# A change to a kernel

A Trainium2 kernel in Tile. Each change is traced through the code before it is run; then its result is given, and at the end why.

## The inputs

From the reference program:

~~~python
D_MODEL = 1024
BATCH = 1
SEQ = 512
DEPTH = 1
DEC_BATCH = 8
DEC_SEQ = 1
PAST_LEN = 4096
PAGE_SIZE = 128
GM_WIDTH = D_MODEL
GM_GROUPS = 4
GM_GROUP_DIM = GM_WIDTH // GM_GROUPS
GM_CHUNK = 128
RET_HEADS = 4
RET_DK = D_MODEL // RET_HEADS
RET_DV = 2 * RET_DK
RET_QK = RET_HEADS * RET_DK
RET_V = RET_HEADS * RET_DV
RET_CHUNK = 128
ROPE_BASE = 10000.0
D_FF = 4 * D_MODEL
EPS = 1e-6
IN_WIDTH = 2 * GM_WIDTH + 2 * RET_QK + 2 * RET_V + 2 * D_MODEL
SPLITS = [GM_WIDTH, 2 * GM_WIDTH, 2 * GM_WIDTH + RET_QK, 2 * GM_WIDTH + 2 * RET_QK,
          2 * GM_WIDTH + 2 * RET_QK + RET_V, 2 * GM_WIDTH + 2 * RET_QK + 2 * RET_V]
kernel_name = "hybrid_gmlp_retention_decoder_step"
_first_inputs = setup_inputs
_narrow_inputs = setup_inputs
~~~

The reference program's inputs, by name, type and shape:

~~~text
x_prompt: float32 [1, 512, 1024]
x_sample: float32 [8, 1, 1024]
state_ret: float32 [1, 8, 4, 256, 512]
norm_mix_g: float32 [1, 1024]
w_in: float32 [1, 1024, 10240]
b_gate: float32 [1, 2048]
gm_ln_g: float32 [1, 1024]
gm_ln_b: float32 [1, 1024]
gm_w_s: float32 [1, 4, 128, 128]
gm_b_s: float32 [1, 4, 128]
w_proj_gm: float32 [1, 1024, 1024]
w_proj_ret: float32 [1, 2048, 1024]
w_out: float32 [1, 1024, 1024]
norm_ffn_g: float32 [1, 1024]
w_up: float32 [1, 1024, 4096]
w_down: float32 [1, 4096, 1024]
norm_final_g: float32 [1024]
~~~

## The kernel

This version passes the check below. Parts that the changes do not touch are left out, as marked.

~~~python
from contextlib import ExitStack
import numpy as np
import concourse.bass as bass
import concourse.tile as tile
from concourse import mybir
from concourse._compat import with_exitstack
F32 = mybir.dt.float32
R = mybir.dt.float32r
AF = mybir.ActivationFunctionType
ALU = mybir.AluOpType
PSUM = bass.MemoryType.PSUM
DRAM = bass.MemoryType.DRAM
P = 128
DM = 1024
SEQ = 512
NS = 8
HC = 260
NH = 4
DK = 256
DV = 512
FF = 4096
EPS = 1e-6
PAST = 4096
N_WARM = 22
LA = 4
PRODS = ("1", "2", "4", "6", "5", "7", "3")
STEPS = ((4, 1, 1, 1), (2, 2, 2, 1), (2, 2, 3, 0))
PLAIN = (("a", 0, 0), ("b", 0, 128), ("c", 4, 0), ("d", 4, 128))
WHERE = {**{q: (k, c) for q, k, c in PLAIN}, "1": (0, 0), "2": (4, 0), "4": (4, 128), "7": ("s", 0), "5": ("s", 1), "6": ("s", 2), "3": ("s", 3)}
OPERAND = {"1": 0, "2": 2, "3": 3, "5": 4, "7": 5, "6": 6, "4": 7}
BANK = {"1": "A", "6": "A", "7": "A", "5": "B", "3": "B", "2": "C", "4": "D"}
NC = 8
GAPS = ((7, 7, 1, 12, 9), (7, 4, 5, 3, 4), (7, 3, 3, 5, 11), (8, 5, 14, 4, 7))
U0, V0, Q0, K0, VR0, GR0, GA0, GB0 = 0, 1024, 2048, 3072, 4096, 6144, 8192, 9216
def f32(ap):
    return ap.bitcast(F32)
def ffn_order():
    for q in "abcd":
# ... lines 39 to 51 left out
def ccols(c):
    return c // 2, (c % 2) * 128
@with_exitstack
def trunk_kernel(ctx: ExitStack, tc: tile.TileContext, t: dict, o: dict):
    nc = tc.nc
    V, S, PE, G = nc.vector, nc.scalar, nc.tensor, nc.gpsimd
    gam = [1.0 - 2.0 ** (-5.0 - h) for h in range(NH)]
    base = ctx.enter_context(tc.tile_pool(name="base", bufs=1))
    ps_mm = ctx.enter_context(tc.tile_pool(name="ps_mm", bufs=2, space=PSUM))
    psx = ExitStack()
    ps_s = psx.enter_context(tc.tile_pool(name="ps_s", bufs=1, space=PSUM))
    ps_x = psx.enter_context(tc.tile_pool(name="ps_x", bufs=2, space=PSUM))
    dram = ctx.enter_context(tc.tile_pool(name="dram", bufs=1, space=DRAM))
    h1_d = dram.tile([8, P, 2 * HC], F32, name="h1_d")
    gb_d = dram.tile([8, P, 2 * HC], F32, name="gb_d")
    row_d = [dram.tile([NS, 1024], F32, name=f"row_d{h}") for h in range(NH)]
    w_in = t["w_in"][0]
    tasks, done = [], set()
    def advance(T):
        try:
            w = next(T[0])
            T[1] = 1 if w is None else w
            return True
        except StopIteration:
            return False
    def spawn(g, now=True):
        T = [g, 1]
        if not now or advance(T):
            tasks.append(T)
    def micro():
        for T in list(tasks):
            if isinstance(T[1], int):
                T[1] -= 1
                if T[1] > 0:
                    continue
            elif not T[1]():
                continue
            if not advance(T):
                tasks.remove(T)
    def has(*keys):
        return lambda: all(k in done for k in keys)
    def until(*keys):
        n = 0
        while not has(*keys)():
            micro()
            n += 1
            assert n < 2000, [k for k in keys if k not in done]
    blocks, halves, sums_of = [], [], set()
    def add_block(src, uses):
        blocks.append(src)
        halves.extend((len(blocks) - 1, k0, c0, label) for label, k0, c0 in uses)
    def add_run(w, c, n, label, i0=0):
        for i in range(0, n, 2):
            add_block(w[:, c + 128 * i:c + 128 * (i + 2)],
                      [(f"{label}{i0 + i + j}", 4 * kh, 128 * j) for j in range(2) for kh in range(2)])
    def add_seven(src, label):
        sums_of.add(len(blocks))
        halves.extend((len(blocks), *WHERE[q], f"{label}_{q}") for q in PRODS)
        blocks.append(src)
    def add_pb(h):
        for i in range(2):
            add_block(t["w_proj_ret"][0][DV * h:DV * (h + 1), 512 * i:512 * (i + 1)],
                      [(f"pb{h}_{4 * i + j}", 0, 128 * j) for j in range(4)])
    def build_stream():
# ... lines 116 to 124 left out
        for h in range(NH):
            add_run(w_in, K0 + DK * h, 2, f"k{h}_")
            add_run(w_in, Q0 + DK * h, 2, f"q{h}_")
            add_run(w_in, VR0 + DV * h, 4, f"vr{h}_")
            add_run(w_in, GR0 + DV * h, 2, f"gr{h}_")
            if h:
                add_pb(h - 1)
            add_run(w_in, GR0 + DV * h + 256, 2, f"gr{h}_", 2)
        add_run(w_in, GB0, 8, "gb")
        add_pb(NH - 1)
# ... lines 135 to 152 left out
    for b, k0, _, _ in halves:
        reads[b] += k0 != "s"
    nth, count = [], [0] * len(blocks)
    for b, _, _, _ in halves:
        nth.append(count[b])
        count[b] += 1
    st = {"part": 0, "split": 0, "use": 0, "sums": 0, "wpool": lambda i: (base, LA + 1)}
    def load_to(n, need=0):
        while st["part"] < min(n, 4 * len(blocks)):
            i, part = divmod(st["part"], 4)
            src = blocks[i]
            kt = src.shape[0] // P
            if part == 0:
                if i >= 3 and reads[i - 3]:
                    assert i > need, i
                    return
                raw_t[i] = base.tile([P, kt, src.shape[1]], F32, tag="raw", bufs=3, name="raw")
            ks = slice(kt * part // 4, kt * (part + 1) // 4)
            nc.sync.dma_start(out=raw_t[i][:, ks], in_=src.rearrange("(k p) c -> p k c", p=P)[:, ks])
            st["part"] += 1
    def sums(b):
        while st["sums"]:
            yield
        st["sums"] = 4
        raw = raw_t[b]
        q11, q12, q21, q22 = (raw[:, k:k + 4, c:c + 128] for c in (0, 128) for k in (0, 4))
        z = sum_t[b] = st["stile"]()
        yield
        for i, x, y in ((1, q21, q22), (2, z[:, 1], q11), (0, q21, q11), (3, z[:, 2], q12)):
# ... lines 182 to 185 left out
    def split(i):
        b, k0, c0, _ = halves[i]
        load_to(4 * (b + 1), b)
        if b in sums_of and b not in sum_t:
            sum_t[b] = None
            spawn(sums(b), now=False)
        pool, bufs = st["wpool"](i)
        wh = pool.tile([P, 4, 128], R, tag="wh", bufs=bufs, name="wh")
        wl = pool.tile([P, 4, 128], R, tag="wl", bufs=bufs, name="wl")
# ... lines 195 to 202 left out
        reads[b] -= k0 != "s"
        st["sums"] -= k0 == "s"
        wt[i] = (wh, wl)
    def split_to(n):
        while st["split"] <= min(n, len(halves) - 1):
            spawn(split(st["split"]))
            st["split"] += 1
    def take(label):
        i = st["use"]
        assert halves[i][3] == label, (halves[i], label)
        split_to(i + LA)
        b, j = halves[i][0], nth[i]
        load_to(4 * (b + 2) + (-(-4 * j // (count[b] - 1)) if j else 0))
        while i not in wt:
            micro()
        st["use"] += 1
        return wt.pop(i)
    def prod(ps, w2, j, k, x2, hhs, first, last):
        (wh, wl), (xh_, xl_) = w2, x2
        for q, (w, x) in enumerate(((wh, xh_), (wh, xl_), (wl, xh_))):
            for hh in hhs:
                PE.matmul(ps[:, hh, :HC], lhsT=w[:, j, :], rhs=x[:, k, hh, :],
                          start=(first and q == 0), stop=(last and q == 2))
    def half(ps, label, x2, k0, first, last, need=None):
        w2 = take(label)
        for j in range(4):
            micro()
            if need is not None:
                until((need, k0 + j))
            prod(ps, w2, j, k0 + j, x2, (0, 1), first and j == 0, last and j == 3)
    def mm_tile():
        return ps_mm.tile([P, 2, 512], F32, tag="mm", name="mm")
    def x_tile():
        return ps_x.tile([P, 4, 128], F32, tag="x", name="xps")
    def item(label, x2, need=None, ps=None):
        ps = mm_tile() if ps is None else ps
        half(ps, label, x2, 0, True, False, need)
        half(ps, label, x2, 4, False, True, need)
        return ps
    def tmp():
        return base.tile([P, 2, HC], F32, tag="tmp", bufs=4, name="tmp")
    def tmp4():
        r = base.tile([P, 2 * HC], F32, tag="m4", bufs=2, name="tmp4")
        return r[:, :512].rearrange("p (a b) -> p a b", a=4)
    def hilo(oh, ol, src):
        S.activation(out=oh, in_=src, func=AF.Copy)
        yield
        V.tensor_tensor(out=ol, in0=src, in1=f32(oh), op=ALU.subtract)
    def flat(z):
        return z.rearrange("p h c -> p (h c)")
    def hs8(z):
        return z.rearrange("p (h s) -> p h s", h=2)
    def halves_of(pt):
        return pt.rearrange("p (h a) b -> p h (a b)", h=2)
    gm = ExitStack()
    xp = ExitStack()
    xpool = xp.enter_context(tc.tile_pool(name="xpool", bufs=1, side="right"))
    gpool = gm.enter_context(tc.tile_pool(name="gpool", bufs=1))
    ident = base.tile([P, P], F32, name="ident")
    xT = gpool.tile([P, 8, 2, HC], F32, tag="gu", name="xT")
    vec = base.tile([P, 40], F32, name="vec")
    src0 = blocks[0].rearrange("(k p) c -> p k c", p=P)
    raw0 = raw_t[0] = base.tile([P, 8, 256], F32, tag="raw", bufs=3, name="raw")
    st["part"] = 4
    def x_in(a, b):
        nc.sync.dma_start(out=xT[:, a:b], in_=t["xT"][:, a:b])
    def w_in0(a, b):
        nc.sync.dma_start(out=raw0[:, a:b], in_=src0[:, a:b])
# ... lines 271 to 282 left out
    ones = base.tile([P, P], F32, name="ones")
    V.memset(ones, 1.0)
    warm = ones.bitcast(mybir.dt.bfloat16)
    neghalf = base.tile([P, 8], F32, name="neghalf")
    G.memset(neghalf, -0.5)
    S.activation(out=neghalf, in_=neghalf, func=AF.Copy)
    ps_w = ps_s.tile([P, 2, 512], F32, tag="st", name="ps_w")
    for i in range(N_WARM):
        PE.matmul(ps_w[:, i % 2, :256], lhsT=warm[:, :P], rhs=warm, start=True, stop=True)
    xh = xpool.tile([P, 8, 2, HC], R, name="xh")
    xl = xpool.tile([P, 8, 2, HC], R, name="xl")
    X = (xh, xl)
    fw = [(base.tile([P, 4, 128], R, tag="wh", bufs=LA + 1, name="wh"),
           base.tile([P, 4, 128], R, tag="wl", bufs=LA + 1, name="wl")) for _ in range(4)]
    st["split"] = st["use"] = 4
    reads[0] = 0
    def first_split(k0, n):
        for j in range(2):
            wh, wl = fw[2 * (k0 // 4) + j]
            ks = slice(k0 % 4, k0 % 4 + n)
            src = raw0[:, k0:k0 + n, 128 * j:128 * (j + 1)]
            S.activation(out=wh[:, ks], in_=src, func=AF.Copy)
            V.tensor_tensor(out=wl[:, ks], in0=src, in1=f32(wh[:, ks]), op=ALU.subtract)
# ... lines 306 to 313 left out
    cbig = base.tile([P, 544], F32, name="cbig")
# ... lines 315 to 319 left out
    sel = base.tile([P, 8], R, name="sel")
    cosr = xpool.tile([P, 2, HC], F32, name="cosr")
    sinr = xpool.tile([P, 2, HC], F32, name="sinr")
    nc.scalar.dma_start(out=cosr, in_=t["c_cos"])
    nc.scalar.dma_start(out=sinr, in_=t["c_sin"])
    def rsqrt_mean(dst, src, scale, n=P):
        V.tensor_scalar(out=dst, in0=src, scalar1=scale, scalar2=EPS, op0=ALU.mult, op1=ALU.add)
        G.tensor_tensor(out=dst, in0=dst, in1=neghalf[:n, :dst.shape[-1]], op=ALU.pow)
    def bcast_rows(rs, out, lag, banks):
        dg = base.tile([P, 2 * HC], F32, tag="m4", bufs=2, name="dg")
        for c in range(4):
            V.tensor_scalar(out=dg[:, 128 * c:128 * (c + 1)], in0=ident, scalar1=rs[:, c:c + 1], scalar2=None,
                            op0=ALU.mult)
        V.tensor_scalar(out=dg[:NS, 512:520], in0=ident[:NS, :NS], scalar1=rs[:NS, 4:5], scalar2=None, op0=ALU.mult)
        yield lag
        pa, pb = banks()
# ... lines 336 to 340 left out
    rb = base.tile([P, 2, HC], F32, tag="rb", name="rb")
    def x_banks():
        return [x_tile().rearrange("p a b -> p (a b)") for _ in range(2)]
    rst = base.tile([P, 5], F32, name="rst")
    def token_rsqrt(pool, sq, key, lag, banks):
        rs = rst
        sqs = pool.tile([P, 8], F32, name="sqs")
        V.memset(rs, 1.0)
        V.tensor_copy(out=hs8(sqs), in_=sq[:, :, 256:HC])
        yield lag[0]
        pt, _ = banks()
# ... lines 352 to 355 left out
        yield
        V.tensor_copy(out=rs[:, 0:4], in_=pt[:, 0:4])
        V.tensor_copy(out=rs[:NS, 4:5], in_=pt[:NS, 4:5])
        rsqrt_mean(rs, rs, 1.0 / DM)
        yield lag[1]
        yield from bcast_rows(rs, rb, lag[2], banks)
        done.add(key)
    def x_norm():
        sq = gpool.tile([P, 2, HC], F32, tag="sw", name="xsq")
        for k in range(8):
            z = sq if k == 0 else tmp()
            S.activation(out=z, in_=xT[:, k], func=AF.Square)
            if k:
                yield 2
                V.tensor_tensor(out=sq, in0=sq, in1=z, op=ALU.add)
        yield from token_rsqrt(gpool, sq, "rb", (4, 2, 3), x_banks)
        yield 9
        V.tensor_tensor(out=cosr, in0=cosr, in1=rb, op=ALU.mult)
        V.tensor_tensor(out=sinr, in0=sinr, in1=rb, op=ALU.mult)
        S.activation(out=sel, in_=cbig[:, 536:544], func=AF.Copy)
        V.tensor_tensor(out=kd, in0=kd, in1=rst[:, 0:4].unsqueeze(1).to_broadcast([P, NH, 4]), op=ALU.mult)
    def scaled(ps):
        z = tmp()
        V.tensor_tensor(out=z, in0=ps[:, :, :HC], in1=rb, op=ALU.mult)
        return z
    smpv = gpool.tile([P, 8, 8], F32, name="smpv")
    lngb = gpool.tile([P, 2, DM], F32, tag="ln", name="lngb")
    lng, lnb = lngb[:, 0], lngb[:, 1]
    bsb = gpool.tile([P, 4, 128], F32, tag="bsb", name="bsb")
    w00 = gpool.tile([P, 4], F32, name="w00")
    ws2 = gpool.tile([P, 4, 2, 128], R, tag="ws2", name="ws2")
    GM = {}
    def ws_prep():
        yield has("rb")
        nc.scalar.dma_start(out=lng, in_=t["gm_ln_g"][0:1, :].to_broadcast([P, DM]))
        nc.scalar.dma_start(out=lnb, in_=t["gm_ln_b"][0:1, :].to_broadcast([P, DM]))
# ... lines 392 to 394 left out
        wsn = flat(gpool.tile([P, 2, HC], F32, tag="sw", name="wsn"))[:, :512].rearrange("p (g i) -> p g i", g=4)
# ... lines 396 to 403 left out
    def v_task(m, ps):
        if m < 2:
            z = gpool.tile([P, 2, 2, HC], F32, tag="xg", bufs=2, name="vraw")[:, 0]
            S.copy(out=z, in_=ps[:, :, :HC])
        yield has("rb")
        if m == 0:
            GM["vtok"] = gpool.tile([P, 4, DM], F32, tag="vtok", name="vtok")
        if m < 2:
            V.tensor_tensor(out=z, in0=z, in1=rb, op=ALU.mult)
        else:
            z = scaled(ps)
        yield
        S.activation(out=z, in_=z, func=AF.Gelu_apprx_tanh)
        yield 3
        V.tensor_copy(out=hs8(smpv[:, m, :]), in_=z[:, :, 256:HC])
        pt = x_tile()
        for c in range(4):
            hh, off = ccols(c)
            PE.transpose(pt[:, c, :], z[:, hh, off:off + 128], ident)
        yield
        (S.copy if m % 2 else V.tensor_copy)(out=GM["vtok"][:, :, 128 * m:128 * (m + 1)], in_=pt)
        done.add(("v", m))
    spawn(x_norm(), now=False)
    ps0, ps1 = mm_tile(), mm_tile()
    for k in range(8):
        micro()
        for m, ps in ((0, ps0), (1, ps1)):
            prod(ps, fw[2 * (k // 4) + m], k % 4, k, X, (0, 1), k == 0, k == 7)
        if k == 3:
            split_to(4)
    spawn(v_task(0, ps0))
    spawn(v_task(1, ps1))
    spawn(ws_prep(), now=False)
    for m in range(2, 8):
        ps = item(f"v{m}", X, ps=ps_s.tile([P, 2, 512], F32, tag="st", name="ps_v2") if m == 2 else None)
        spawn(v_task(m, ps))
    vnh = gpool.tile([P, 4, DM], R, tag="vnh", name="vnh")
    vnl = gpool.tile([P, 4, DM], R, tag="vnl", name="vnl")
    gu = gpool.tile([P, 8, 2, HC], F32, tag="gu", name="gu")
    al = gpool.tile([P, 8, 2, HC], R, name="al")
    mixs = gpool.tile([P, 8, 8], F32, name="mixs")
    mv = gpool.tile([P, 5, 2], F32, name="mv")
    gvs = gpool.tile([NS, DM], F32, tag="vs", name="gvs")
    def ln(src, c, n):
        junk = gpool.tile([P, 2, 2, HC], F32, tag="xg", bufs=2, name="junkl").rearrange("p a h c -> p (a h c)")[:n, :DM]
        mu, rs = mv[:n, c, 0:1], mv[:n, c, 1:2]
        S.activation(out=junk, in_=src, func=AF.Copy, accum_out=mu)
        yield
        V.tensor_scalar(out=mu, in0=mu, scalar1=-1.0 / DM, scalar2=None, op0=ALU.mult)
        yield
        S.activation(out=junk, in_=src, func=AF.Square, bias=mu, accum_out=rs)
        V.scalar_tensor_tensor(out=src, in0=src, scalar=mu, in1=lng[:n], op0=ALU.add, op1=ALU.mult)
        yield 5
        rsqrt_mean(rs, rs, 1.0 / DM, n)
        yield 3
        V.scalar_tensor_tensor(out=src, in0=src, scalar=rs, in1=lnb[:n], op0=ALU.mult, op1=ALU.add)
        yield
        if c < 4:
            yield from hilo(vnh[:, c, :], vnl[:, c, :], src)
            done.add(("vn", c))
            return
        G.dma_start(out=o["gm_v"].rearrange("l s o d -> (l s o) d"), in_=src)
        yield 5
        pt = x_tile()
        pv = pt[:, 0, :64].rearrange("p (k s) -> p k s", k=8)
        for k in range(8):
            PE.transpose(pv[:, k, :], src[:, 128 * k:128 * (k + 1)], ident[:NS, :NS])
        yield 14
        for g in range(4):
            V.tensor_scalar(out=mixs[:, 2 * g:2 * g + 2, :], in0=pv[:, 2 * g:2 * g + 2, :],
                            scalar1=w00[:, g:g + 1], scalar2=bsb[:, g, 0:1], op0=ALU.mult, op1=ALU.add)
        done.add("mixs")
    def ln_all():
        yield has(*[("v", m) for m in range(8)])
        vtok = GM["vtok"]
        spawn(ln(vtok[:, 0, :], 0, P))
        yield
        for j in range(2):
            pt = x_tile()
            for k in range(4):
                PE.transpose(pt[:NS, k, :], smpv[:, 4 * j + k, :], ident)
            yield
            S.copy(out=gvs[:, 512 * j:512 * (j + 1)], in_=pt[:NS].rearrange("p a b -> p (a b)"))
        yield 5
        spawn(ln(vtok[:, 1, :], 1, P))
        yield 8
        spawn(ln(gvs, 4, NS))
        yield 12
        spawn(ln(vtok[:, 2, :], 2, P))
        yield 8
        spawn(ln(vtok[:, 3, :], 3, P))
    def gating_all():
        yield has("ws", "mixs", *[("vn", c) for c in range(4)])
        yield
        GM["ah"] = gpool.tile([P, 8, 2, HC], R, tag="vtok", name="ah")
        for ct in range(8):
            yield has(("u", ct))
            g = ct // 2
            m4 = tmp4()
            pw = ps_s.tile([P, 2, 512], F32, tag="st", name="ps_g") if ct % 2 else None
            for hh in range(2):
                pt = x_tile().rearrange("p (a l) b -> p a l b", a=2) if pw is None else \
                    pw[:, hh].rearrange("p (a l b) -> p a l b", a=2, l=2)
                for a in range(2):
                    c = 2 * hh + a
                    cs = slice(128 * ct, 128 * (ct + 1))
                    PE.matmul(pt[:, a], lhsT=vnh[:, c, cs], rhs=ws2[:, g], start=True, stop=False,
                              skip_group_check=True)
                    PE.matmul(pt[:, a, 0], lhsT=vnl[:, c, cs], rhs=ws2[:, g, 0], start=False, stop=True,
                              skip_group_check=True)
                yield 2
                if pw is None:
                    z = m4[:, 2 * hh:2 * hh + 2]
                    S.copy(out=z, in_=pt[:, :, 1])
                    V.tensor_tensor(out=z, in0=pt[:, :, 0], in1=z, op=ALU.add)
            if pw is not None:
                pv = pw.rearrange("p h (a l b) -> p (h a) l b", a=2, l=2)
                S.copy(out=m4, in_=pv[:, :, 1])
                V.tensor_tensor(out=m4, in0=pv[:, :, 0], in1=m4, op=ALU.add)
            spawn(gate_evac(ct, g, m4))
    def gate_evac(ct, g, m4):
        V.tensor_tensor(out=m4, in0=m4, in1=bsb[:, g, :].unsqueeze(1).to_broadcast([P, 4, 128]), op=ALU.add)
        a = gu[:, ct]
        V.tensor_tensor(out=a[:, :, 256:HC], in0=a[:, :, 256:HC], in1=hs8(mixs[:, ct, :]), op=ALU.mult)
        V.tensor_tensor(out=a[:, :, 0:256], in0=a[:, :, 0:256], in1=halves_of(m4), op=ALU.mult)
        yield 8
        yield from hilo(GM["ah"][:, ct], al[:, ct], a)
        done.add(("a", ct))
    def u_task(m, ps):
        z = scaled(ps)
        yield 4
        S.activation(out=gu[:, m], in_=z, func=AF.Gelu_apprx_tanh)
        done.add(("u", m))
    spawn(ln_all(), now=False)
    spawn(gating_all(), now=False)
    for m in range(8):
        spawn(u_task(m, item(f"u{m}", X)))
    def ga_task(m, ps):
        if m % 2 == 0:
            GM["gaz"] = gpool.tile([P, 2, 2, HC], F32, tag="xg", bufs=2, name="gaz")
        z = GM["gaz"][:, m % 2]
        V.tensor_tensor(out=z, in0=ps[:, :, :HC], in1=rb, op=ALU.mult)
        GM["ga", m] = z
        yield 8
        S.activation(out=z, in_=z, func=AF.Sigmoid, bias=b_gate[:, m:m + 1])
        done.add(("ga", m))
    def pa_task(m, y):
        z = GM["ga", m]
        yield has(("ga", m))
        V.tensor_tensor(out=z, in0=z, in1=y, op=ALU.mult)
        G.dma_start(out=h1_d[m], in_=flat(z))
    def a_sums():
        yield has(*[("a", m) for m in range(8)])
        th, tl = (gpool.tile([P, 15, HC], R, tag=n, name=n) for n in ("vnh", "vnl"))
        tx = gpool.tile([P, 2, HC], R, tag="sw", name="tx")
        g16 = gu.rearrange("p k h c -> p (k h) c")
        GM["t"] = lambda k, i: (tx[:, 0], tx[:, 1]) if 4 * k + i == 15 else (th[:, 4 * k + i], tl[:, 4 * k + i])
        for k in range(4):
            yield
            r = gpool.tile([P, 3, HC], F32, tag="ws2", name="ar")
            r3 = gpool.tile([P, 1, HC], F32, tag="bsb", name="ar3")
# ... lines 565 to 578 left out
    def a_snap(b, q, src):
        yield
        z = GM["snap", b, q] = gpool.tile([P, HC], F32, tag={"6": "ws2", "5": "bsb"}.get(q, "vs"), name="asnap")
        S.copy(out=z, in_=src)
        done.add(("asnap", b, q))
# ... lines 584 to 596 left out
    def pa_product(b, q):
# ... lines 598 to 602 left out
        ps = GM[b, tag]
        wh, wl = take(f"pa{b}_{q}")
        for k in range(4):
            if k % 2 == 0:
                micro()
            if op > 3:
                until(("at", k))
                xh_, xl_ = GM["t"](k, op - 4)
            else:
                xh_, xl_ = (z[:, k + 4 * (op // 2), op % 2] for z in (GM["ah"], al))
            for n, (w, x) in enumerate(((wh, xh_), (wh, xl_), (wl, xh_))):
                PE.matmul(ps, lhsT=w[:, k, :], rhs=x, start=(q in "1524" and k + n == 0), stop=(k == 3 and n == 2),
                          skip_group_check=True)
        done.add(("pa", b, q))
        if q in "1657":
            spawn(a_snap(b, q, ps))
    def ga_items(a, n):
        for m in range(a, a + n):
            spawn(ga_task(m, item(f"ga{m}", X)))
    st["stile"] = lambda: gpool.tile([P, 4, 4, 128], F32, tag="ln", name="sums")
    ga_items(0, 4)
    until(("a", 0))
    spawn(a_sums(), now=False)
    for m in range(2):
        spawn(pa_task(m, item(f"pa{m}", (GM["ah"], al), "a")[:, :, :HC]))
    for b in range(1, 4):
        if b < 3:
            ga_items(2 * b + 2, 2)
        for q in PRODS:
            pa_product(b, q)
        until(("pae", b))
    while len(tasks):
        micro()
    gm.close()
    late = ctx.enter_context(tc.tile_pool(name="late", bufs=1))
    acc = late.tile([P, 8, 2, HC], F32, tag="acc", name="pbacc")
    hs = ExitStack()
    hp = hs.enter_context(tc.tile_pool(name="hp", bufs=1))
    state = t["state_ret"][0]
    rT = {}
    def rot():
        return hp.tile([P, 2, HC], F32, tag="rot", bufs=4, name="rot")
    def pb_items(h):
        until(("rs", h), *[("r", h, e) for e in range(4)])
        for m in range(8):
            ps = mm_tile()
            half(ps, f"pb{h}_{m}", rT[h], 0, True, True)
            yield m, ps
        done.add(("pb", h))
    class Head:
        pass
    def rope_first(ps):
        a, b = rot(), rot()
        V.tensor_tensor(out=a, in0=ps[:, :, :HC], in1=cosr, op=ALU.mult)
        V.tensor_tensor(out=b, in0=ps[:, :, :HC], in1=sinr, op=ALU.mult)
        return a, b
    def rope_second(ps, a, b):
        c, d = rot(), rot()
        V.tensor_tensor(out=c, in0=ps[:, :, :HC], in1=sinr, op=ALU.mult)
        V.tensor_tensor(out=d, in0=ps[:, :, :HC], in1=cosr, op=ALU.mult)
        V.tensor_tensor(out=a, in0=a, in1=c, op=ALU.subtract)
        V.tensor_tensor(out=b, in0=b, in1=d, op=ALU.add)
    def make_head(h):
        H = Head()
        g = gam[h]
        H.smp = hp.tile([P, 8, 8], F32, tag="smp", bufs=2, name="smp")
        H.ot = {}
        H.sp = {}
        def samp_cols(j, z):
            V.tensor_copy(out=hs8(H.smp[:, j, :]), in_=z[:, :, 256:HC])
        def k_task(ps, a, b):
            rope_second(ps, a, b)
            yield has(("step", h - 1, 3)) if h else 1
            H.kh = hp.tile([P, 2, 2, HC], R, tag="vkh", name="kh")
            H.kl = hp.tile([P, 2, 2, HC], R, tag="vkl", name="kl")
            H.kth = hp.tile([P, 4, DK], R, tag="kth", name="kth")
            H.ktl = hp.tile([P, 4, DK], R, tag="ktl", name="ktl")
# ... lines 680 to 696 left out
        def q_task(ps, a, b):
            rope_second(ps, a, b)
            yield
            H.q = hp.tile([P, 2, 4, 2, 128], R, tag="q", name="q")
# ... lines 701 to 728 left out
            H.sh = hp.tile([P, 4, 128], R, tag="sh", name="sh")
            H.sl = hp.tile([P, 4, 128], R, tag="sl", name="sl")
            yield from hilo(H.sh, H.sl, m4)
            done.add(("s", h))
        def v_task(e, ps):
            z = tmp()
            S.copy(out=z, in_=ps[:, :, :HC])
            yield
            V.tensor_tensor(out=hs8(H.smp[:, 4 + e, :]), in0=z[:, :, 256:HC], in1=rb[:, :, 256:HC], op=ALU.mult)
            done.add(("vs", h, e))
            yield
            yield has(("s", h))
            if e == 0:
                H.vh = hp.tile([P, 4, DV], R, tag="vkh", name="vh")
                H.vl = hp.tile([P, 4, DV], R, tag="vkl", name="vl")
            pt = x_tile()
            for c in range(4):
                hh, off = ccols(c)
                PE.transpose(pt[:, c, :], z[:, hh, off:off + 128], ident)
            yield
            es = slice(128 * e, 128 * (e + 1))
            yield from hilo(H.vh[:, :, es], H.vl[:, :, es], pt)
            done.add(("vt", h, e))
        def o_norm(c, po):
            ss = hp.tile([P, 1], F32, tag="ss", bufs=2, name="ss")
            ob = hp.tile([P, DV], F32, tag="ob", bufs=4, name="ob")
            S.activation(out=ob, in_=po, func=AF.Square, accum_out=ss)
            S.activation(out=ob, in_=po, func=AF.Copy)
            yield
            V.tensor_scalar(out=ss, in0=ss, scalar1=og2[:, h:h + 1], scalar2=EPS, op0=ALU.mult, op1=ALU.add)
            G.tensor_tensor(out=ss, in0=ss, in1=neghalf[:, 0:1], op=ALU.pow)
            yield
            V.tensor_scalar(out=ss, in0=ss, scalar1=og[:, h:h + 1], scalar2=None, op0=ALU.mult)
            yield
            S.activation(out=ob, in_=ob, func=AF.Copy, scale=ss)
            H.ot[c] = ob
            done.add(("o", h, c))
        def steps():
            yield has(("kt", h), ("s", h), *[("vt", h, e) for e in range(4)])
            yield 2
            st_ps = ps_s.tile([P, 2, DV], F32, tag="st", name="st_ps")
            Sh = Sl = None
            for c in range(4):
                hh, off = ccols(c)
                po = x_tile().rearrange("p a b -> p (a b)")
                mms = [(H.sh[:, c, :], H.vh[:, c, :]), (H.sh[:, c, :], H.vl[:, c, :]), (H.sl[:, c, :], H.vh[:, c, :])]
                if c:
                    for d in range(2):
                        qh, ql = H.q[:, d, c, 0], H.q[:, d, c, 1]
                        mms += [(qh, Sh[:, d, :]), (ql, Sh[:, d, :]), (qh, Sl[:, d, :])]
                for n, (a, b) in enumerate(mms):
                    PE.matmul(po, lhsT=a, rhs=b, start=(n == 0), stop=(n == len(mms) - 1))
                spawn(o_norm(c, po))
                yield
                for d in range(2):
                    ks = slice(128 * d, 128 * (d + 1))
                    for n, (a, b) in enumerate(((H.kth, H.vh), (H.kth, H.vl), (H.ktl, H.vh))):
                        PE.matmul(st_ps[:, d, :], lhsT=a[:, c, ks], rhs=b[:, c, :],
                                  start=(c == 0 and n == 0), stop=(c == 3 and n == 2), skip_group_check=True)
                done.add(("step", h, c))
                yield
                if c < 3:
                    Sh = hp.tile([P, 2, DV], R, tag="Sh", name="Sh")
                    Sl = hp.tile([P, 2, DV], R, tag="Sl", name="Sl")
                    dec = float(g ** (128 * (c + 1)))
                    for d in range(2):
                        S.activation(out=Sh[:, d], in_=st_ps[:, d], func=AF.Copy, scale=dec)
                        yield
                        V.scalar_tensor_tensor(out=Sl[:, d], in0=st_ps[:, d], scalar=dec, in1=f32(Sh[:, d]),
                                               op0=ALU.mult, op1=ALU.subtract)
                    yield 3
                else:
                    dec = float(g ** 511)
                    for d in range(2):
                        fin = base.tile([P, 2 * HC], F32, tag="m4", bufs=2, name="fin")
                        S.activation(out=fin[:, :DV], in_=st_ps[:, d, :], func=AF.Copy, scale=dec)
                        G.dma_start(out=o["new_p"][0, 0, h, 128 * d:128 * (d + 1), :], in_=fin[:, :DV])
                        yield 14
        def gr_task(e, ps):
            z = scaled(ps)
            yield
            sg = rot()
            S.activation(out=sg, in_=z, func=AF.Silu)
            yield
            if e == 0:
                H.sgs = hp.tile([P, 4, 2, 4], F32, tag="sgs", bufs=2, name="sgs")
            V.tensor_copy(out=H.sgs[:, e], in_=sg[:, :, 256:HC])
            done.add(("sgs", h, e))
            yield has(*([("pb", h - 1)] if h else []), *[("o", h, c) for c in range(4)])
            yield 3
            if h not in rT:
                rT[h] = (hp.tile([P, 4, 2, HC], R, tag="rh", name="rh"),
                         hp.tile([P, 4, 2, HC], R, tag="rl", name="rl"))
            rh, rl = rT[h]
            pt = x_tile()
            for c in range(4):
                PE.transpose(pt[:, c, :], H.ot[c][:, 128 * e:128 * (e + 1)], ident)
            yield
            z = sg[:, :, 0:256]
            V.tensor_tensor(out=z, in0=halves_of(pt), in1=z, op=ALU.mult)
            yield
            yield from hilo(rh[:, e, :, 0:256], rl[:, e, :, 0:256], z)
            done.add(("r", h, e))
        sview = state[:, h].rearrange("s (b i) e -> s b i e", i=16)
        oview = o["new_s"][0][:, h].rearrange("s (b i) e -> s b i e", i=16)
        def sp_load(i):
            if i < 16:
                H.sp[i] = hp.tile([P, DV], F32, tag="sp", bufs=5, name="sp")
                nc.sync.dma_start(out=H.sp[i], in_=sview[:, :, i, :])
        def samples():
            yield has(*([("rs", h - 1)] if h else []), *[("vs", h, e) for e in range(4)])
            yield 3
            for j in range(2):
# ... lines 842 to 846 left out
                srow = hp.tile([NS, 512], F32, tag="os", bufs=1, name="srow")
# ... lines 848 to 853 left out
            qp = hp.tile([P, 16], F32, tag="qp", bufs=2, name="qp")
            kp = hp.tile([P, 16], F32, tag="kp", bufs=2, name="kp")
            vp = hp.tile([P, DV], F32, tag="vp", name="vp")
            so = hp.tile([P, DV], F32, tag="so", name="so")
# ... lines 858 to 863 left out
            for i in range(16):
# ... lines 865 to 873 left out
                else:
                    V.scalar_tensor_tensor(out=so, in0=sp, scalar=qp[:, i:i + 1], in1=so, op0=ALU.mult, op1=ALU.add)
                yield st["gap"] - 2
                sp_load(i + 3)
            soh, sol = (hp.tile([P, DV], R, tag=tag, bufs=n, name="so2") for tag, n in (("vp", 1), ("sp", 5)))
# ... lines 879 to 884 left out
            ss = hp.tile([P, 1], F32, tag="ss", bufs=2, name="ss_s")
            os_ = hp.tile([NS, DV], F32, tag="os", bufs=1, name="os_")
# ... lines 887 to 899 left out
            yield
            rs = tmp4()[:, 0, :32].rearrange("p (e s) -> p e s", e=4)
            for hh in range(2):
                z = rs[:, :, 4 * hh:4 * hh + 4]
                V.tensor_tensor(out=z, in0=pv[:, :, 4 * hh:4 * hh + 4], in1=H.sgs[:, :, hh], op=ALU.mult)
            yield
            for hh in range(2):
                yield from hilo(rh[:, :, hh, 256:HC], rl[:, :, hh, 256:HC], rs[:, :, 4 * hh:4 * hh + 4])
            done.add(("rs", h))
        H.k_task, H.q_task, H.v_task, H.gr_task = k_task, q_task, v_task, gr_task
        H.steps, H.samples = steps, samples
        return H
    def acc_task(h, m, ps):
        if h == 1:
            S.copy(out=acc[:, m], in_=ps[:, :, :HC])
        else:
            V.tensor_tensor(out=acc[:, m], in0=acc[:, m], in1=ps[:, :, :HC], op=ALU.add)
    for h in range(NH):
        H = make_head(h)
        st["gap"] = GAPS[h][0]
        a, b = rope_first(item(f"k{h}_0", X))
        spawn(H.k_task(item(f"k{h}_1", X), a, b))
        spawn(H.samples(), now=False)
        spawn(H.steps(), now=False)
        a, b = rope_first(item(f"q{h}_0", X))
        spawn(H.q_task(item(f"q{h}_1", X), a, b))
        st["gap"] = GAPS[h][1]
        for e in range(4):
            spawn(H.v_task(e, item(f"vr{h}_{e}", X)))
        st["gap"] = GAPS[h][2]
        for e in range(4):
            if h and e == 2:
                st["gap"] = GAPS[h][3]
                for m, ps in pb_items(h - 1):
                    acc_task(h, m, ps)
                st["gap"] = GAPS[h][4]
            spawn(H.gr_task(e, item(f"gr{h}_{e}", X)))
    st["gap"] = 4
    def gb_task(m, ps):
        z = scaled(ps)
        b = rot()
        nc.sync.dma_start(out=flat(b), in_=h1_d[m])
        yield 6
        S.activation(out=z, in_=z, func=AF.Sigmoid, bias=b_gate[:, 8 + m:9 + m])
        yield 7
        G.dma_start(out=gb_d[m], in_=flat(z))
        V.tensor_tensor(out=acc[:, m], in0=acc[:, m], in1=z, op=ALU.mult)
        yield 8
        V.tensor_tensor(out=acc[:, m], in0=acc[:, m], in1=b, op=ALU.add)
        done.add(("gb", m))
    for m in range(8):
        spawn(gb_task(m, item(f"gb{m}", X)))
    until(*[("gb", m) for m in range(8)])
    xp.close()
    f0s = ExitStack()
    f0 = f0s.enter_context(tc.tile_pool(name="f0", bufs=1, side="right"))
    h2 = (f0.tile([P, 8, 2, HC], R, name="hh_t"), f0.tile([P, 8, 2, HC], R, name="hl_t"))
    lds = {}
    def ld(pool, tag, i):
        a = pool.tile([P, 2, HC], F32, tag=tag, bufs=4, name="ld")
        if i < 8:
            nc.sync.dma_start(out=flat(a), in_=gb_d[i])
        else:
            nc.sync.dma_start(out=a, in_=t["xT"][:, i - 8])
        lds[i] = a
    def h_task(m, ps):
        z = lds.pop(m)
        V.tensor_tensor(out=z, in0=z, in1=ps[:, :, :HC], op=ALU.mult)
        V.tensor_tensor(out=z, in0=z, in1=acc[:, m], op=ALU.add)
        yield 9
        yield from hilo(h2[0][:, m], h2[1][:, m], z)
        done.add(("h", m))
    for i in range(3):
        ld(hp, "rot", i)
    for m, ps in pb_items(NH - 1):
        spawn(h_task(m, ps))
        if m < 5:
            ld(hp, "rot", m + 3)
    until(("h", 7))
    hs.close()
    fsm = ctx.enter_context(tc.tile_pool(name="fsm", bufs=1))
    st["stile"] = lambda: fsm.tile([P, 4, 4, 128], F32, tag="sums", name="sums")
    gps = ExitStack()
    gp = gps.enter_context(tc.tile_pool(name="gp", bufs=1))
    f0b = f0s.enter_context(tc.tile_pool(name="f0b", bufs=1, side="right"))
    XS = (gp.tile([P, 4, 8, HC], R, name="xsh"), gp.tile([P, 4, 8, HC], R, name="xsl"))
    x1 = late.tile([P, 8, 2, HC], F32, tag="acc", name="x1")
    sq = fsm.tile([P, 2, HC], F32, name="sq")
# ... lines 988 to 1002 left out
    def xs_sums():
        for k in range(4):
            yield has(("sq", k + 4))
            yield 2
            q = fsm.tile([P, 4, HC], F32, tag="xq", name="xq")
            r = fsm.tile([P, 4, HC], F32, tag="xr", name="xr")
# ... lines 1009 to 1021 left out
    spawn(xs_sums(), now=False)
    for i in range(8, 11):
        ld(f0b, "ld", i)
    for m in range(8):
        spawn(wo_task(m, item(f"wo{m}", h2, "h")))
        if m < 5:
            ld(f0b, "ld", m + 11)
    psx.close()
    ps_u = ctx.enter_context(tc.tile_pool(name="ps_u", bufs=1, space=PSUM))
    def bank(tag):
        return ps_u.tile([P, 512], F32, tag=tag, name=f"b{tag}")
    def norm_banks():
        return bank("C"), bank("D")
    def ffn_norm():
        yield has(*[("sq", m) for m in range(8)])
        yield
        yield from token_rsqrt(fsm, sq, "rb2", (4, 3, 4), norm_banks)
        f0s.close()
        F["pool"] = ctx.enter_context(tc.tile_pool(name="f1", bufs=1, side="right"))
        fin_setup(F["pool"])
        done.add("f1")
    F, U = {}, {}
    def snap(b, key, src):
        yield
        z = U[b, key] = fsm.tile([P, HC], F32, tag="snap", bufs=4, name="snap")
        S.copy(out=z, in_=src)
        done.add(("snap", b, key))
    def up_task(b):
# ... lines 1050 to 1056 left out
        if b % 2 == 0:
            yield has("f1")
            F["a", b // 2] = [F["pool"].tile([P, 4, 2, HC], R, tag=n, bufs=2, name=n) for n in ("ah2", "al2")]
# ... lines 1060 to 1063 left out
    def act_task(b, i, x, y):
        yield has("rb2")
        V.scalar_tensor_tensor(out=y, in0=x, scalar=0.0, in1=rb, op0=ALU.max, op1=ALU.mult)
        yield 2
        S.activation(out=y, in_=y, func=AF.Square)
        yield 2
        f = 2 * (b % 2) + i
        ah, al = F["a", b // 2]
        yield from hilo(ah[:, f], al[:, f], y)
        done.add(("a2", b // 2, f))
    def up_plain(q):
# ... lines 1075 to 1077 left out
        ps, w2 = U["plain", i], take(f"up0_{q}")
        for j in range(4):
            micro()
            until(("g", 4 * kh + j))
            for n, (w, x) in enumerate(((w2[0], XS[0]), (w2[0], XS[1]), (w2[1], XS[0]))):
                for hh in range(2):
                    PE.matmul(ps[:, hh, :HC], lhsT=w[:, j, :], rhs=x[:, j, 2 * kh + hh], start=(kh + j + n == 0),
                              stop=(kh == 1 and j == 3 and n == 2))
        if kh == 1:
            spawn(plain_task(i, ps), now=False)
    def plain_task(i, ps):
        yield has("f1")
        if i == 0:
            F["a", 0] = [F["pool"].tile([P, 4, 2, HC], R, tag=n, bufs=2, name=n) for n in ("ah2", "al2")]
        yield from act_task(0, i, ps[:, :, :HC], tmp())
    def up_product(b, q):
# ... lines 1094 to 1097 left out
        if first:
            if q == "1" and b > 1:
                until(("snap", b - 1, "7"))
            U[b, tag] = bank(tag)
        ps, op = U[b, tag][:, :HC], OPERAND[q]
        wh, wl = take(f"up{b}_{q}")
        for k in range(4):
            if k % 2 == 0:
                micro()
            if op > 3:
                until(("xs", k))
            xh_, xl_ = XS[0][:, k, op], XS[1][:, k, op]
            for n, (w, x) in enumerate(((wh, xh_), (wh, xl_), (wl, xh_))):
                PE.matmul(ps, lhsT=w[:, k, :], rhs=x, start=(first and k + n == 0), stop=(k == 3 and n == 2),
                          skip_group_check=True)
        done.add(("u", b, q))
        if q in "1657":
            spawn(snap(b, q, ps))
    def down_task(m, ps):
        yield
        V.tensor_tensor(out=x1[:, m], in0=x1[:, m], in1=ps[:, :, :HC], op=ALU.add)
    def fin_setup(pool):
        F["sq"] = pool.tile([P, 2, HC], F32, name="fin_sq")
        F["z"] = pool.tile([P, 2, HC], F32, name="fin_z")
        F["rs"] = pool.tile([P, 2, 3], F32, name="rs3")
    def fin_task(m, ps, hh):
        x = x1[:, m, hh]
        V.tensor_tensor(out=x, in0=x, in1=ps, op=ALU.add)
        yield
        z = F["sq"][:, hh] if m == 0 else F["z"][:, hh] if m == 7 else tmp()[:, 0]
        S.activation(out=z, in_=x, func=AF.Square)
        if 0 < m < 7:
            yield
            V.tensor_tensor(out=F["sq"][:, hh], in0=F["sq"][:, hh], in1=z, op=ALU.add)
        done.add(("fin", m, hh))
    cols = (slice(0, 128), slice(128, 256), slice(HC - 128, HC))
    def fin_norm(hh):
# ... lines 1135 to 1149 left out
        if hh == 0:
            yield
        rs = F["rs"][:, hh, :]
        for a, b in ((rs[:, 0:2].unsqueeze(2), za[:, :, 0:1]), (rs[:, 2:3], pts[2])):
            V.tensor_scalar(out=a, in0=b, scalar1=1.0 / DM, scalar2=EPS, op0=ALU.mult, op1=ALU.add)
        done.add(f"sums{hh}")
        G.tensor_tensor(out=rs, in0=rs, in1=neghalf[:, :3], op=ALU.pow)
        if hh:
            while rest:
# ... lines 1159 to 1161 left out
        dg = base.tile([P, 2 * HC], F32, tag="m4", bufs=2, name="dg2")[:, :HC]
        for q, n in enumerate((128, 128, 4)):
            V.tensor_scalar(out=dg[:, 128 * q:128 * q + n], in0=ident[:, 128 - n:], scalar1=rs[:, q:q + 1],
                            scalar2=None, op0=ALU.mult)
        if hh == 0:
# ... lines 1167 to 1177 left out
    def fin_pair(hh, m, pb):
        for i in (m, m + 1):
            y = x1[:, i, hh]
            V.scalar_tensor_tensor(out=y, in0=y, scalar=g_fin[:, i:i + 1], in1=pb, op0=ALU.mult, op1=ALU.mult)
        q = nc.scalar if m % 4 else nc.sync
        q.dma_start(out=o["yT"][:, m:m + 2, hh], in_=x1[:, m:m + 2, hh])
    spawn(ffn_norm(), now=False)
    n_last = len(halves) - 8
    for kind, c, q in ffn_order():
        if kind == "u":
            up_product(c, q) if c else up_plain(q)
        elif c < NC - 1:
            until(*[("a2", c, k) for k in range(4)])
            ps = mm_tile()
            half(ps, f"dn{c}_{q}", F["a", c], 0, True, True)
            spawn(down_task(q, ps))
    gps.close()
    wp = ctx.enter_context(tc.tile_pool(name="wp", bufs=1))
    st["wpool"] = lambda i: (base, LA + 1) if i < n_last + 4 else (wp, 4)
    spawn(fin_norm(0), now=False)
    spawn(fin_norm(1), now=False)
    ww = {}
    for hh in range(2):
        for m in range(8):
# ... lines 1202 to 1206 left out
            for i, k in enumerate((0, 1, 3, 2)):
                if k % 2 == 0:
                    micro()
                until(("a2", NC - 1, k))
                for n, (w, x) in enumerate(((wh, ah), (wh, al), (wl, ah))):
                    PE.matmul(ps, lhsT=w[:, k, :], rhs=x[:, k, hh, :], start=(i + n == 0), stop=(i == 3 and n == 2))
            spawn(fin_task(m, ps, hh))
    while tasks:
        micro()
def constants():
# ... lines 1217 to 1232 left out
    for s in range(NS):
        tab[16 * s:16 * (s + 1), 536 + s] = 1.0
    return {"c_ident": np.eye(P, dtype=np.float32), "c_tab": tab.astype(np.float32),
            "c_cos": np.cos(ang).astype(np.float32), "c_sin": np.sin(ang).astype(np.float32)}
_INS = ["x_prompt", "x_sample", "state_ret", "norm_mix_g", "w_in", "b_gate", "gm_ln_g", "gm_ln_b", "gm_w_s", "gm_b_s",
        "w_proj_gm", "w_proj_ret", "w_out", "norm_ffn_g", "w_up", "w_down", "norm_final_g"]
_OUTS = [("yT", (P, 8, 2, HC)), ("new_p", (1, 1, NH, DK, DV)), ("new_s", (1, NS, NH, DK, DV)),
         ("gm_v", (1, NS, 1, DM))]
def layout(inputs):
    a = {n: np.ascontiguousarray(inputs[n]) for n in _INS}
    x, xs = a["x_prompt"][0], a["x_sample"][:, 0]
    cols = np.concatenate([x[:256], xs[:4], x[256:], xs[4:]], axis=0)
    a["xT"] = np.ascontiguousarray(cols.reshape(2, HC, 8, P).transpose(3, 2, 0, 1))
    vecs = np.concatenate([a["norm_mix_g"][0], a["norm_ffn_g"][0], a["b_gate"][0], a["norm_final_g"]]).reshape(40, P)
    a["vecs"] = np.ascontiguousarray(vecs.T)
    a["wsT"] = np.ascontiguousarray(a["gm_w_s"][0].transpose(2, 0, 1))
    a.update(constants())
    return a
def _build(arrays):
    import concourse.bacc as bacc
    nc = bacc.Bacc("TRN2", target_bir_lowering=False, num_devices=1)
    t = {}
    for name, a in arrays.items():
        t[name] = nc.dram_tensor(f"in_{name}", a.shape, mybir.dt.from_np(a.dtype), kind="ExternalInput").ap()
    o = {name: nc.dram_tensor(f"out_{name}", shape, F32, kind="ExternalOutput").ap() for name, shape in _OUTS}
    with tile.TileContext(nc) as tc:
        with tc.manual_schedule():
            trunk_kernel(tc, t, o)
    return nc
def kernel(**inputs):
    from concourse.bass_utils import run_bass_kernel_spmd
    arrays = layout(inputs)
    nc = _build(arrays)
    r = run_bass_kernel_spmd(nc, [{f"in_{n}": a for n, a in arrays.items()}], core_ids=[0])
    out = {n: r.results[0][f"out_{n}"] for n, _ in _OUTS}
    rows = np.ascontiguousarray(out["yT"].transpose(2, 3, 1, 0)).reshape(2, HC, DM)
    y_p, y_s = (np.ascontiguousarray(z) for z in (rows[:, :256], rows[:, 256:]))
    return (y_p.reshape(1, SEQ, DM), y_s.reshape(NS, 1, DM), out["new_p"], out["new_s"], out["gm_v"])
~~~

## The check

Each version is built for the chip and then run in the instruction-level simulator with its race detector on. The run must end, and the outputs must be finite and agree with the reference within bounds. A version can fail by a data race, a semaphore race, a deadlock, NaN or inf, wrong values, a read of memory that it has not written, or a refusal by the build. The simulator fills memory that was never written with NaN and refuses most reads of bytes that still belong to an earlier tile. Tile gives a tile its slot at its first write; tiles of one tag take their slots in the order in which the code first writes them, while other ready work may be reordered; a deadlock over slots is found when the kernel is built. The race detector takes semaphore waits and drains, with what follows from them, as order. Queue order serves between TensorE's matmuls and transposes, except in the row-tile case below; on another engine it does not order a compute instruction's write after an earlier compute instruction's read, whatever the distance. It also counts as data races, when nothing orders them, two engines on one PSUM bank and 32-partition quadrant, reads included; two matmuls from different row tiles of one tiling mode into one bank and quadrant; and two Pool instructions in which different Q7 cores both read or both write the same 16 partitions, the cores being counted from each operand's start partition. A wait on an engine's compute instruction covers its earlier compute instructions. Most reads of SBUF or PSUM bytes last written under another tensor's name are refused, padding included.

## Change 1, to the kernel above

~~~diff
--- before.py
+++ after.py
@@ -233,7 +233,11 @@
     def mm_tile():
         return ps_mm.tile([P, 2, 512], F32, tag="mm", name="mm")
     def x_tile():
+        turn["n"] = (turn["n"] + 1) % turn["of"]
+        if turn["n"] == 2:
+            return ps_s.tile([P, 2, 512], F32, tag="st", name="xps3")[:, 0].rearrange("p (a b) -> p a b", a=4)
         return ps_x.tile([P, 4, 128], F32, tag="x", name="xps")
+    turn = {"n": 0, "of": 2}
     def item(label, x2, need=None, ps=None):
         ps = mm_tile() if ps is None else ps
         half(ps, label, x2, 0, True, False, need)
@@ -437,6 +441,8 @@
     for m in range(2, 8):
         ps = item(f"v{m}", X, ps=ps_s.tile([P, 2, 512], F32, tag="st", name="ps_v2") if m == 2 else None)
         spawn(v_task(m, ps))
+        if m >= 4 and "rb" in done:
+            turn["of"] = 3
     vnh = gpool.tile([P, 4, DM], R, tag="vnh", name="vnh")
     vnl = gpool.tile([P, 4, DM], R, tag="vnl", name="vnl")
     gu = gpool.tile([P, 8, 2, HC], F32, tag="gu", name="gu")
@@ -495,6 +501,7 @@
     def gating_all():
         yield has("ws", "mixs", *[("vn", c) for c in range(4)])
         yield
+        turn["of"] = 2
         GM["ah"] = gpool.tile([P, 8, 2, HC], R, tag="vtok", name="ah")
         for ct in range(8):
             yield has(("u", ct))
@@ -634,6 +641,7 @@
     while len(tasks):
         micro()
     gm.close()
+    turn["of"] = 3
     late = ctx.enter_context(tc.tile_pool(name="late", bufs=1))
     acc = late.tile([P, 8, 2, HC], F32, tag="acc", name="pbacc")
     hs = ExitStack()
@@ -766,6 +774,7 @@
         def steps():
             yield has(("kt", h), ("s", h), *[("vt", h, e) for e in range(4)])
             yield 2
+            turn["of"] = 2
             st_ps = ps_s.tile([P, 2, DV], F32, tag="st", name="st_ps")
             Sh = Sl = None
             for c in range(4):
@@ -803,6 +812,8 @@
                         fin = base.tile([P, 2 * HC], F32, tag="m4", bufs=2, name="fin")
                         S.activation(out=fin[:, :DV], in_=st_ps[:, d, :], func=AF.Copy, scale=dec)
                         G.dma_start(out=o["new_p"][0, 0, h, 128 * d:128 * (d + 1), :], in_=fin[:, :DV])
+                        if d:
+                            turn["of"] = 3
                         yield 14
         def gr_task(e, ps):
             z = scaled(ps)
@@ -933,7 +944,10 @@
                 for m, ps in pb_items(h - 1):
                     acc_task(h, m, ps)
                 st["gap"] = GAPS[h][4]
-            spawn(H.gr_task(e, item(f"gr{h}_{e}", X)))
+            ps = item(f"gr{h}_{e}", X)
+            if h and e == 1:
+                until(("rs", h - 1))
+            spawn(H.gr_task(e, ps))
     st["gap"] = 4
     def gb_task(m, ps):
         z = scaled(ps)
~~~

### Trace

1. The diff, hunk by hunk.
- `x_tile` now counts calls in `turn`. When the count is 2 it returns half 0 of a `[P, 2, 512]` tile of `ps_s`, tag "st" (one slot, two banks), viewed as `[P, 4, 128]`.
- The v loop sets `turn["of"] = 3` once `m >= 4` and "rb" is done.
- `gating_all` sets it back to 2 before its loop.
- After `gm.close()` it becomes 3.
- `steps` sets 2 before `st_ps` is made.
- `steps` sets 3 after the last `fin` read (d = 1).
- The head loop adds `until(("rs", h - 1))` before spawning `gr_task(1)`.

2. Run the counter. With of = 2, n goes 1, 0, 1, 0, so "st" is never chosen. With of = 3, n goes 1, 2, 0, which gives x, st, x. On a switch from 3 to 2 at n = 2, the next n is 3 % 2 = 1; from n = 1 it is 0. So 2 is never hit while of = 2. `turn` is assigned after the `def` but before any call, and only its entries are altered, so the closure is good.

3. Shape and legality. `[:, 0]` is `[P, 512]` F32, which is 2048 bytes, exactly one bank. The rearrange gives `[P, 4, 128]`, the same as the old tile. Users index `pt[:, c, :]`, `pt[:NS]` and `pt[:, 0, :64]`, all valid on the view. Only TensorE writes it and ScalarE or VectorE reads it in the printed users. No pool grows: the tag already holds `[P, 2, 512]` F32 tiles. The unused half is never read through the view.

4. Does the x tag lose distance? Under of = 3 the order is x, st, x, x, st, x, so an x slot returns after three calls. Across 3 to 2, for example x(a), st(b), x(c), x(d), x(e): d reuses a at distance 3, and e reuses c at distance 2, as before. Across 2 to 3 the distance is never below two calls. Two x_tile uses of "st" are three calls apart.

5. The "st" slot in the v phase. The earlier tenants are `ps_w` and `ps_v2` (m = 2). Can an `xps3` be written while `ps_v2` still lacks its emitted reader? `v_task(2)` yields `has("rb")` and then runs `z = scaled(ps)`. The switch needs "rb" in `done`, seen by the main loop after item m >= 4. `x_norm` was spawned before `v_task(2)`, so it stands earlier in `tasks`; the micro that adds "rb" reaches `v_task(2)` afterwards and emits `scaled`. If "rb" was already done at the spawn, the many micros of items v3 and v4 resume it. The reader precedes every `xps3` in code.

6. Holds in that phase. `v_task` transposes, yields once, then copies. `ln_all` does the same for each j. `ln` with c = 4 holds `pt` over `yield 14`. In that span the other printed users are finished: the eight v tasks gate `ln_all`, and the two j tiles of `ln_all` are read before `ln(gvs, 4, NS)` starts. `u_task` takes none. `ws_prep` is partly left out, but step 4 shows that rotation never shortens its reuse distance.

7. Gating: `ps_g` takes "st" for odd ct. Could an `xps3` be outstanding? The gate waits on "ws", "mixs" and all "vn". "mixs" is added after the reads of `pv`, and the v tasks and gvs copies come before the `ln` calls. Then of = 2 before the first ct, so no `xps3` falls between `ps_g` tiles. of stays 2 until `while len(tasks): micro()` has drained every task. Only then does `turn["of"] = 3` follow.

8. Heads: `st_ps` is live from c = 0 to the d = 1 copy, over many yields. An x_tile in "st" during that span would wait for a reader far behind it. `turn["of"] = 2` is set before `st_ps`, and 3 returns only after `S.activation(out=fin[:, :DV], in_=st_ps[:, d, :]...)` for d = 1. The `yield 14` after d = 0 keeps of = 2. Can `steps` of two heads overlap, with one restoring 3 under the other? `steps(h+1)` needs all "vt" of h+1, and `v_task` there needs "s" and eight items of that head. `("step", h, 3)` is followed by a few micros, one `yield 14` and the restore. `steps(h)` must have started for `gr_task(h)` to get its "o", and `pb_items(h)` comes only after the v items of h+1. The k wait on `("step", h - 1, 3)` gates "kt" of h+1, and four v items at eight or more micros each lie after it. No overlap follows.

9. Who may hold an `xps3` when `st_ps` is first written? `k_task`, `q_task` and `v_task` of the head are finished through "kt", "s" and "vt" (the first two partly left out; their keys gate the start). `gr_task(h)` waits for "o" of the same head. `gr_task(h-1)` needs "pb" of h-2 and "o" of h-1, both long past. `samples` remains, partly left out. Its printed tail yields once before `V.tensor_tensor(out=z, in0=pv..., in1=H.sgs...)`. If `st_ps` is first written in that one-micro gap, PE waits for a VectorE read that is emitted next micro; VectorE work emitted in between would have to depend on PE work after that write to close a cycle. The `st_ps` reads on VectorE come at least two yields later, and c = 0's `o_norm` reads its own `po`. The printed lines show no cycle; the unseen part is a residual risk.

10. The bank itself. `xps3` uses bank 0 of the pair and `st_ps[:, 0]` uses the same bank in the next tenancy. Is stale accumulation possible? `st_ps` starts with `start=(c == 0 and n == 0)` for each d, each d in its own bank. The Trainium skill's PSUM page says `first_mm` clears the written bits over the whole bank in the written quadrants, so earlier transposes leave nothing that is added. Two engines meeting on the bank are held apart by the slot release: the new tenant's first write waits for the old tenant's readers.

11. Written bytes: `v_task` and `gr_task` write all four c before reading. `ln_all` writes `pt[:NS, k, :]` for four k and reads `pt[:NS]`. `ln` writes eight k of 8 columns and reads those. No printed read touches bytes of the previous "st" name.

12. The new `until(("rs", h - 1))`. Before, at e = 2, `pb_items(h - 1)` began with `until(("rs", h), ...)` for that head, straight after `gr_task(1)` was spawned, with no item in between. The wait only moves ahead of that spawn, so the count against 2000 stays alike. Does "rs" of h-1 need `gr_task(h, 1)`? It uses `H.sgs` of h-1 and `rh`, `rl`; all gr tasks of h-1 were spawned in the prior head. The held `ps` is one of two mm tiles, and no printed task takes an mm tile during `until`. `gr_task(h, 0)` may hold one `rot` while blocked on "pb", as it already could. The later `sg` request only comes after more releases. No cycle.

13. After `psx.close()`, `norm_banks` and `bank` are used in the printed lines instead of `x_tile`, so "st" is not reached after its pool ends.

14. Weighing. The riskiest access is an `xps3` in "st" beside `st_ps`. The `turn["of"] = 2` line ahead of `st_ps`, with the restore after the d = 1 copy, closes it for printed users. The remaining doubt is a long hold in `samples`, which would show as a slot deadlock in the build. The forecast is a pass.

Verdict before the run: it passes the check (chance of passing: 77 in 100).

### Result

The version passed the check. It also gave the right result on a Trainium2 chip.

## Why change 1 passed

A near version deadlocked:

~~~text
DeadlockException: Deadlock detected!
Tile xps3_472 (needed by I-474, InstMatmult from kernel.py::341) is waiting for a slot of tag 'st' of pool 'ps_s' (bufs=1); all of that tag's slots are held by ps_v2_301.
Tile raw_838 (needed by I-839, InstDMACopy from kernel.py::171) is waiting for a slot of tag 'raw' (without tag= or offset=, a tile's tag is its name) of pool 'base' (bufs=3); all of that tag's slots are held by raw_356, raw_522, raw_692.
If the tiles on a line above must be live at the same time, raise bufs= for their tag or give some of them another tag.
  line 1279, in kernel: nc = _build(arrays)
  line 1272, in _build: with tile.TileContext(nc) as tc:
~~~

From that version to this one:

~~~diff
--- before.py
+++ after.py
@@ -442,5 +442,5 @@
         ps = item(f"v{m}", X, ps=ps_s.tile([P, 2, 512], F32, tag="st", name="ps_v2") if m == 2 else None)
         spawn(v_task(m, ps))
-        if m == 3:
+        if m >= 4 and "rb" in done:
             turn["of"] = 3
     vnh = gpool.tile([P, 4, DM], R, tag="vnh", name="vnh")
~~~

The easiest place to break is the one "st" slot while `ps_v2` holds it. Its reader in `v_task(2)` is `z = scaled(ps)`, which multiplies by `rb` and is emitted only after `yield has("rb")`. `rb` itself is made through `x_banks`, that is `x_tile`: `token_rsqrt` takes tiles, then `bcast_rows(rs, rb, ...)` runs `pa, pb = banks()`.

The near version set `turn["of"] = 3` at `m == 3`, whether or not "rb" was done. Its message has `xps3_472`, needed by a matmul (I-474), waiting for "st" held by `ps_v2_301`. That matmul is in `bcast_rows`: the change adds four lines above it, so its line 341 is line 337 of the kernel above, among the left-out lines 336 to 340 that follow `pa, pb = banks()`. The cycle is then: `rb` needs `xps3`, `xps3` needs `ps_v2` released, and that release needs `rb`. The waiting `raw_838` is likely a consequence.

`if m >= 4 and "rb" in done:` opens the third slot only after `done.add(key)`, which follows `bcast_rows`. By then `x_norm` takes no more tiles, and `v_task(2)`, later in `tasks`, emits its reader in that micro pass or, if spawned after "rb", in a following one, before any later `xps3`. The rule is from the message: a first write to a full tag waits for a release. Later, `turn["of"] = 2` ahead of `st_ps` keeps `x_tile` off "st" until its last printed read.

The trace in hindsight. The forecast was right. Step 5 decided it: it asked whether `xps3` can meet an unread `ps_v2`, and closed on "rb" in `done`. It did not name the cycle, in which the tiles that make `rb` come from `x_tile`; step 14 ranked `st_ps` as riskiest instead.

Step 8's "four v items at eight or more micros each lie after it" is false as a guarantee: `k_task` waits as a task while the main loop goes on, so none of the four need follow the wait's end, and "No overlap follows" is not proved by it. Step 7's "the v tasks and gvs copies come before the `ln` calls" is false for the first call: `ln_all` spawns `ln(vtok[:, 0, :], 0, P)` ahead of the gvs copies. Nothing turns on it, since "mixs" comes from `ln(gvs, 4, NS)`, which follows them.

Steps 6, 9 and 12 leaned partly on left-out lines of `ws_prep` and `samples`. The pass settles the doubt over `samples` for this build, and the chip run agreed.

To carry over. When a shared helper starts borrowing another tag's only slot, check whether the current holder's release depends on a value that the helper's own tiles still have to produce. Open the borrowing only after that value is done and the holder's reader is emitted.
